# A change to a kernel

A Trainium2 kernel in raw Bass. Each change is traced through the code before it is run; then its result is given, and at the end why.

## The inputs

From the reference program:

~~~python
D_MODEL = 1024
BATCH = 1
SEQ = 256
DEPTH = 2
HEAD_DIM = 64
N_Q_HEADS = 8
N_KV_HEADS = 2
GQA_GROUP = N_Q_HEADS // N_KV_HEADS
WINDOW = 128
ROPE_THETA = 10000.0
RET_HEADS = 4
RET_QK_DIM = 128
RET_V_DIM = 2 * RET_QK_DIM
RET_CHUNK = 128
RET_THETA = 10000.0
D_FF = 4 * D_MODEL
EPS = 1e-6
ATT_Q = N_Q_HEADS * HEAD_DIM
ATT_KV = N_KV_HEADS * HEAD_DIM
RET_QK = RET_HEADS * RET_QK_DIM
RET_V = RET_HEADS * RET_V_DIM
SPLIT_SIZES = (ATT_Q, ATT_KV, ATT_KV, RET_QK, RET_QK, RET_V, RET_V, D_MODEL, D_MODEL)
W_IN = sum(SPLIT_SIZES)
SPLIT_POINTS = tuple(int(v) for v in np.cumsum(SPLIT_SIZES)[:-1])
ATT_WIDTH = D_MODEL // 2
HEAD_DIM_2 = 128
ATT_HEADS = ATT_WIDTH // HEAD_DIM_2
ROT_DIM = HEAD_DIM_2 // 4
ROPE_THETA_2 = 500000.0
MOBA_BLOCK = 256
MOBA_TOPK = 3
Q_CHUNK = 128
POOL_WIDTH = D_MODEL // 2
POOL_WINDOWS = (2, 4, 8, 16)
POOL_GROUPS = len(POOL_WINDOWS)
POOL_GROUP_W = POOL_WIDTH // POOL_GROUPS
EVEN_IN = 4 * ATT_WIDTH + 2 * POOL_WIDTH
S5_STATE = 64
def setup_inputs(seed=0):
    out = dict(first_inputs(seed))
    for name, value in second_inputs(seed + 1).items():
        if name != "x":
            out[name + "_2"] = value
    return out
def setup_inputs(seed=0):
    import zlib
    import numpy as np
    out = dict(_drawn_inputs(seed))
    spreads = {}
    factors = {'o_lam_re_2': 8.0,
     'o_b_re_2': 2.979,
     'o_b_im_2': 3.315,
     'o_c_re_2': 2.919,
     'o_c_im_2': 3.127,
     'o_glu_b_2': 8.0,
     'o_ln_b_2': 8.0}
    for name, (base, spread) in spreads.items():
        noise = np.random.default_rng([zlib.crc32(name.encode()), seed]).standard_normal(out[name].shape)
        drawn = base * np.exp(spread * noise) if base else spread * noise
        out[name] = jnp.asarray(drawn.astype(out[name].dtype))
    for name, factor in factors.items():
        out[name] = (out[name] * factor).astype(out[name].dtype)
    return out
~~~

## The kernel

This version passes the check below. Parts that the changes do not touch are left out, as marked.

~~~python
from contextlib import ExitStack
import concourse.bass as bass
import numpy as np
from concourse import mybir
F32 = mybir.dt.float32
F32R = mybir.dt.float32r
ALU = mybir.AluOpType
ACT = mybir.ActivationFunctionType
AX_X = mybir.AxisListType.X
P = 128
D = 1024
SEQ = 256
DEPTH = 2
T = SEQ // P
KD = D // P
COLS = 512
KP = 4
# ... lines 18 to 25 stand in the diff
PAIRS = Q_HEADS // 2
RET_HEADS = 4
RET_QK = 128
RET_V = 256
BLOCK = 32
BLOCKS = P // BLOCK
# ... lines 32 to 35 left out
POOL_PAD = 16
# ... lines 37 to 40 left out
HALF = 4
# ... lines 42 to 57 left out
W_IN_GROUPS = len(W_IN_START)
AKV_WIDTH = 256
PIECE_Y = 2 * W_IN_GROUPS
PIECE_B = (PIECE_Y, PIECE_Y + 3)
PIECE_A = (PIECE_Y + 2, PIECE_Y + 5)
PIECE_O = PIECE_Y + 6
PIECE_MLP = PIECE_O + 4
UP_AHEAD = 3
MLP_STEPS = [("up", f) for f in range(UP_AHEAD)]
for f in range(F_GROUPS):
    MLP_STEPS += [("down", f)] + ([("up", f + UP_AHEAD)] if f + UP_AHEAD < F_GROUPS else [])
UP_PIECE = [PIECE_MLP + 2 * MLP_STEPS.index(("up", f)) for f in range(F_GROUPS)]
# ... lines 70 to 73 left out
PIECES = PIECE_MLP + 4 * F_GROUPS
USE_YB = (W_IN_GROUPS, W_IN_GROUPS + 2)
USE_YA = (W_IN_GROUPS + 1, W_IN_GROUPS + 3)
USE_O = W_IN_GROUPS + 4
USE_UP = USE_O + 2
USES = USE_UP + F_GROUPS
# ... lines 80 to 94 left out
NORMS = 2 * DEPTH + 5
# ... lines 96 to 105 left out
SPLIT_RING = 3
AHEAD = 2
V_MIX, V_MLP, V_LRE, V_LIM, V_PSC, V_D, V_GLUB, V_LNG, V_LNB, V_SINK, V_DT, V_COLS = (
    0, 16, 32, 48, 64, 68, 72, 80, 84, 88, 104, 120)
PHASES = 2
X_PHASE, MLP_PHASE = range(PHASES)
KEPT_TABLES = ("ident", "minus_half", "odd_group_row", "odd_group_state", "stacked_eye")
LATE_TABLES = ("causal", "att2_cos", "att2_sin", "pool_first")
def shape_constants():
    f = np.float32
    part = np.arange(P)
# ... lines 117 to 133 left out
    before = np.where(part[None, :] > part[:, None], 0.0, NEG)
# ... lines 135 to 139 left out
    first = np.arange(POOL_PAD)
# ... lines 141 to 146 left out
    at, where = 0, {}
    order = list(KEPT_TABLES) + [n for n in tabs if n not in KEPT_TABLES + LATE_TABLES] + list(LATE_TABLES)
# ... lines 149 to 152 left out
def build_program(nc, ins, consts, where, out):
    ctx = ExitStack()
    with ctx:
        def sb(name, shape, dt=F32):
            return ctx.enter_context(nc.sbuf_tensor(name, shape, dt))
        def sem(name):
            return ctx.enter_context(nc.semaphore(name))
# ... lines 160 to 163 left out
        ident = tab("ident")
# ... lines 165 to 167 left out
        w_hi = sb("w_hi", [P, SPLIT_RING, KP, COLS], F32R)
        w_lo = sb("w_lo", [P, SPLIT_RING, KP, COLS], F32R)
# ... lines 170 to 172 left out
        hT_hi, hT_lo = hT[:, :, 0, :], hT[:, :, 1, :]
# ... lines 174 to 194 left out
        vec = sb("vec", [P, V_COLS])
# ... lines 196 to 199 left out
        mean = sb("mean", [P, NORMS, T])
        rstd = sb("rstd", [P, NORMS, T])
        half_rstd = sb("half_rstd", [P, DEPTH, T])
        rstd2 = sb("rstd2", [P, DEPTH, T])
# ... lines 204 to 297 left out
        u_rows = area(18432, T, 512)
        u_moved = area(17408, T * BLOCKS, COLS // BLOCKS)
        u_turned = area(16384, HALF, SEQ)
# ... lines 301 to 350 left out
        bank = ctx.enter_context(nc.psum_tensor("bank", [P, 8, 512], F32))
        OUT = [bank[:, 0, :], bank[:, 1, :]]
# ... lines 353 to 363 left out
        ROWS_T = [bank[:, i, :] for i in (6, 7, 3, 4)]
# ... lines 365 to 379 left out
        hi_ready = sem("hi_ready")
        lo_ready = sem("lo_ready")
        lo_pool_ready = sem("lo_pool_ready")
        piece_used = sem("piece_used")
        out0_done = sem("out0_done")
        pool_upper = sem("pool_upper")
        out_free = [sem(f"out_free{i}") for i in range(2)]
        step_ready = sem("step_ready")
        sq_done = [sem(f"sq_done{t}") for t in range(T)]
        mean_ready = sem("mean_ready")
# ... lines 390 to 399 left out
        turned = sem("turned")
        turned_hi = sem("turned_hi")
        turned_lo = sem("turned_lo")
# ... lines 403 to 435 left out
        rows_stored = sem("rows_stored")
        row_blocks = sem("row_blocks")
        blocks_turned = sem("blocks_turned")
        r_hi = sem("r_hi")
        r_lo = sem("r_lo")
        m_ready = sem("m_ready")
# ... lines 442 to 447 stand in the diff
        x_mlp = sem("x_mlp")
        down0_done = sem("down0_done")
        xg_ready = sem("xg_ready")
        final_scaled = sem("final_scaled")
# ... lines 452 to 508 left out
        class Order:
# ... lines 510 to 516 left out
            def link(self, ins):
                self.mark(ins)
                self.settle()
# ... lines 520 to 523 left out
        def square_piece(w, c, half):
            return w.rearrange("(k p) n -> p k n", p=P)[:, half * KP:half * KP + KP, c * COLS:(c + 1) * COLS]
# ... lines 526 to 542 left out
        def stat_count(n, t):
            if n in (2 * DEPTH + 2, 2 * DEPTH + 3):
                return T * (2 * DEPTH + 1) + 2 * t + n - 2 * DEPTH - 1
            return T * (n if n <= 2 * DEPTH else n - 1) + t + 1
# ... lines 547 to 553 left out
        def whole(eng, n, t):
            if t == 0:
                eng.wait_ge(out0_done, n + 1)
            else:
                eng.wait_ge(piece_used, last_piece(n) + 1)
# ... lines 559 to 607 left out
        def _(sp):
# ... lines 609 to 612 left out
            def load(piece):
                p = n[0]
                if p == 4:
                    sp.dma_start(vec[:, :], ins["vectors"]).then_inc(vec_landed, 16)
                    sp.dma_start(const[:, 0:FIRST_TABLES], consts[:, 0:FIRST_TABLES]).then_inc(ident_landed, 16)
                    for t in range(T):
                        sp.dma_start(x[:, t, :], ins["x"][0, t * P:(t + 1) * P, :]).then_inc(x_landed[t], 16)
                if p == 5:
                    sp.dma_start(const[:, FIRST_TABLES:TURN_TABLES], consts[:, FIRST_TABLES:TURN_TABLES]).then_inc(const_landed, 16)
                if p == 8:
                    sp.dma_start(const[:, TURN_TABLES:], consts[:, TURN_TABLES:]).then_inc(tables_landed, 16)
                    sp.dma_start(conv_w[:, :], ins["o_dw_2"]).then_inc(conv_w_landed, 16)
                if p == O_PIECE + 6:
                    sp.wait_ge(s5_mats, 5)
                elif RAW_SLOTS[p] in RAW_SLOTS[:p]:
                    piece_split(sp, raw_before(p))
                if p == 0:
                    first_part(0).then_inc(first_landed, 16)
                    first_part(1).then_inc(second_landed, 16)
                elif p == 2:
                    sp.dma_start(raw_at(2)[:, 0:KP // 2, :], piece[:, 0:KP // 2, :]).then_inc(third_landed, 16)
                    sp.dma_start(raw_at(2)[:, KP // 2:KP, :], piece[:, KP // 2:KP, :]).then_inc(raw_landed[RAW_SLOTS[2]], 16)
                elif p == 1:
                    first_part(2).then_inc(raw_landed[0], 16)
                    first_part(3).then_inc(raw_landed[1], 16)
                else:
                    sp.dma_start(raw_at(p)[:, :, 0:piece.shape[2]], piece).then_inc(raw_landed[RAW_SLOTS[p]], 16)
                n[0] += 1
# ... lines 641 to 646 left out
            def blocks_moved(l, piece):
# ... lines 648 to 675 left out
                if piece == 25:
                    sp.wait_ge(rows_stored, 16 * (STORES * l + T))
# ... lines 678 to 683 left out
                if piece == PIECE_O + 2:
# ... lines 685 to 687 left out
                    sp.wait_ge(rows_stored, 16 * (STORES * l + 2 * T))
# ... lines 689 to 692 left out
            def fetch_probs(l, i):
                n = l * PAIRS + i
                sp.wait_ge(p_stored, 16 * (n + 1))
                if n >= 2:
# ... lines 697 to 708 stand in the diff
            for l in range(DEPTH):
                for g in range(W_IN_GROUPS):
                    for half in range(2):
                        load(w_in_piece(l, g, half))
# ... lines 713 to 723 left out
                for i, (kind, f) in enumerate(MLP_STEPS):
                    if l == DEPTH - 1 and i == 2:
                        for t in range(T):
                            sp.wait_ge(out_free[t], l * USES + USE_UP)
                        sp.dma_start(g_final, ins["g_final"].partition_broadcast(P)).then_inc(g_first_landed, 16)
                        sp.dma_start(g_pre[0], ins["pre_norm_g_2"][0].partition_broadcast(P)).then_inc(g_first_landed, 16)
                        for b, w in enumerate(("o_c_re_2", "o_c_im_2")):
                            sp.dma_start(c_in[:, b, :, :], ins[w][0].rearrange("(s g) p o -> (g p) s o", g=2)).then_inc(s5_landed, 16)
                        for b, w in enumerate(("o_b_re_2", "o_b_im_2")):
                            sp.dma_start(b_in[:, b, :, :], ins[w][0].rearrange("(j g) i p -> (g i) j p", g=8)).then_inc(s5_landed, 16)
                    for c in range(2):
# ... lines 735 to 743 stand in the diff
            def store_qk2(i):
                sp.wait_ge(rope2_done, T * (i + 1))
                store_rows(qk2_bounce[i].rearrange("(t p) n -> p t n", p=P), (zq, zk)[i], rows2_stored[i])
            def fetch_qk2(i):
                sp.wait_ge(rows2_stored[i], 16)
                fetch_blocks(qk2_moved[i], qk2_bounce[i], rows2_blocks[i])
            for g in range(6):
# ... lines 751 to 759 left out
                if g == 1:
                    sp.wait_ge(piece_used, E_PIECE)
                    sp.dma_start(pool_w[:, :, :], ins["e_pool_w_2"][0].rearrange("g c d -> c g d")).then_inc(poolw_landed, 16)
# ... lines 763 to 809 left out
        def _(pe):
            def piece_ready(p):
                piece_split(pe, p)
            def out_ready(n, t):
                if n > 0:
                    pe.wait_ge(out_free[t], 1 if n == AQ else n)
            def products(parts, start, stop, shared=False, rows_hi=None, rows_lo=None):
                for i, (dst, a_hi, a_lo, b_hi, b_lo, rows_moving) in enumerate(parts):
                    first, last_one = start and i == 0, stop and i == len(parts) - 1
                    if rows_hi is not None:
                        rows_hi(i)
                    pe.matmul(dst, a_hi, b_hi, start=first, stop=False, skip_group_check=shared)
                    if rows_lo is None:
                        pe.matmul(dst, a_hi, b_lo, start=False, stop=False, skip_group_check=shared)
                        mm = pe.matmul(dst, a_lo, b_hi, start=False, stop=last_one, skip_group_check=shared)
                    elif rows_moving:
                        pe.matmul(dst, a_lo, b_hi, start=False, stop=False, skip_group_check=shared)
                    else:
                        pe.matmul(dst, a_hi, b_lo, start=False, stop=False, skip_group_check=shared)
                if rows_lo is not None:
                    for i, (dst, a_hi, a_lo, b_hi, b_lo, rows_moving) in enumerate(parts):
                        rows_lo(i)
                        last_one = stop and i == len(parts) - 1
                        if rows_moving:
                            mm = pe.matmul(dst, a_hi, b_lo, start=False, stop=last_one, skip_group_check=shared)
                        else:
                            mm = pe.matmul(dst, a_lo, b_hi, start=False, stop=last_one, skip_group_check=shared)
                return mm
            def products_upper(parts, p, start, stop, shared=False):
                for i, (dst, a_hi, a_lo, b_hi, b_lo, rows_moving) in enumerate(parts):
                    pe.matmul(dst, a_hi, b_hi, start=(start and i == 0), stop=False, skip_group_check=shared)
                    if rows_moving:
                        pe.matmul(dst, a_hi, b_lo, start=False, stop=False, skip_group_check=shared)
                    else:
                        pe.matmul(dst, a_lo, b_hi, start=False, stop=False, skip_group_check=shared)
                piece_ready(p)
                for i, (dst, a_hi, a_lo, b_hi, b_lo, rows_moving) in enumerate(parts):
                    last_one = stop and i == len(parts) - 1
                    if rows_moving:
                        mm = pe.matmul(dst, a_lo, b_hi, start=False, stop=last_one, skip_group_check=shared)
                    else:
                        mm = pe.matmul(dst, a_hi, b_lo, start=False, stop=last_one, skip_group_check=shared)
                return mm
# ... lines 853 to 856 left out
            def tokens_out(n, p0, pieces, in_hi, in_lo, width=COLS, turn=None, halves=(0, 1), rows_ready=None,
                           banks_free=None, between=None):
                for i in range(pieces):
# ... lines 860 to 867 left out
                    for t in range(T):
# ... lines 869 to 873 left out
                        k0 = halves[i] * KP
# ... lines 875 to 937 left out
                def part(rows, w, k, t, start=False, stop=False):
                    return pe.matmul(OUT[t], rows[:, k, tile(t)], w[:, k // KP, k % KP, :], start=start, stop=stop)
# ... lines 940 to 1025 left out
            def turn_rows(src, ready, need, groups=((0,), (1,), (2, 3)), tiles=range(T)):
                for banks in groups:
                    for t in tiles:
                        for i in banks:
                            pe.wait_ge(ready(t), need(t, i))
                            for k in (2 * i, 2 * i + 1):
                                c = (k % 2) * SEQ + t * P
                                last = pe.transpose(ROWS_T[i][:, c:c + P], src[:, t, k * P:(k + 1) * P], ident)
                            if t == T - 1:
                                last.then_inc(turned, 1)
# ... lines 1036 to 1098 left out
            def mixed_out(l):
                n, p = l * USES + USE_O, l * PIECES + PIECE_O
                def parts(i, t):
                    at, s = slice(t * P, (t + 1) * P), (p + i) % SPLIT_RING
                    return [(OUT[t], hT_hi[:, i * KP + kk, at], hT_lo[:, i * KP + kk, at], w_hi[:, s, kk, :], w_lo[:, s, kk, :], False)
                            for kk in range(KP)]
                def turned_half(ready):
                    return lambda i: pe.wait_ge(ready, 3 * l + 2 + i // 2) if i % 2 == 0 else None
                pe.wait_ge(hi_ready, p + 1)
# ... lines 1108 to 1111 left out
                for i in (2, 3):
                    for t in range(T):
                        pe.wait_ge(m_ready, 4 * l + T + t + 1)
                        for k in (2 * i, 2 * i + 1):
                            c = (k % 2) * SEQ + t * P
                            last = pe.transpose(ROWS_T[i][:, c:c + P], h[:, t, k * P:(k + 1) * P], ident)
                    last.then_inc(mix_turned, 1)
                out_ready(n, 1)
                products(parts(0, 1), True, False).then_inc(piece_used, 1)
                piece_ready(p + 1)
# ... lines 1122 to 1129 stand in the diff
                    last = pe.transpose(TILE_T[t][i][:, k * P:(k + 1) * P], h[:, t, (KP * i + k) * P:(KP * i + k + 1) * P], ident)
                last.then_inc(turned, 1)
            def turn_tile(m, t):
                for i in range(2):
# ... lines 1134 to 1140 stand in the diff
                        p = l * PIECES + DOWN_PIECE[f] + c
                        piece_ready(p)
                        s = p % SPLIT_RING
                        k0 = (f % 2) * HALF
                        parts = [(ACC[t][c], uT_hi[:, k0 + j, at], uT_lo[:, k0 + j, at], w_hi[:, s, j, :], w_lo[:, s, j, :], False)
                                 for j in range(HALF)]
                        if t == T - 1 and c == 1:
                            products(parts[:3], False, False)
                            turn_tile(0, 0)
                            products(parts[3:], False, True).then_inc(piece_used, 1)
                        else:
                            products(parts, False, True).then_inc(down0_done if t == 0 else piece_used, 1)
            def mixer_first(m, n, p):
                s = [(p + i) % SPLIT_RING for i in range(2)]
                at = [slice(t * P, (t + 1) * P) for t in range(T)]
                def part(w, a, i, t, first=False, last_one=False):
                    for k in range(KP):
                        last = pe.matmul(OUT[t], a[:, KP * i + k, at[t]], w[:, s[i], k, :], start=(first and k == 0),
                                         stop=(last_one and k == KP - 1))
                    return last
                for t in range(T):
# ... lines 1162 to 1166 left out
                    pe.wait_ge(turned_hi, tile_turns(m, t, 0))
# ... lines 1168 to 1184 left out
            def odd_first(n, p):
                s = [(p + i) % SPLIT_RING for i in range(2)]
                at = [slice(t * P, (t + 1) * P) for t in range(T)]
                def part(w, a, i, t, first=False, last_one=False, blocks=range(KP)):
                    for k in blocks:
                        last = pe.matmul(OUT[t], a[:, KP * i + k, at[t]], w[:, s[i], k, :], start=(first and k == 0),
                                         stop=(last_one and k == KP - 1))
                    return last
# ... lines 1193 to 1195 left out
                pe.wait_ge(turned_hi, tile_turns(1, 0, 0))
                part(w_hi, hT_hi, 0, 0, first=True)
                part(w_lo, hT_hi, 0, 0)
                pe.wait_ge(hi_ready, p + 2)
                pe.wait_ge(turned_hi, tile_turns(1, 0, 1))
                part(w_hi, hT_hi, 1, 0)
                pe.wait_ge(turned_lo, tile_turns(1, 0, 0))
                part(w_hi, hT_lo, 0, 0)
                pe.wait_ge(turned_lo, tile_turns(1, 0, 1))
# ... lines 1205 to 1209 left out
                pe.wait_ge(turned_hi, tile_turns(1, 1, 0))
                part(w_hi, hT_hi, 0, 1, first=True)
                part(w_lo, hT_hi, 0, 1)
                pe.wait_ge(turned_hi, tile_turns(1, 1, 1))
                part(w_hi, hT_hi, 1, 1)
                pe.wait_ge(turned_lo, tile_turns(1, 1, 0))
                part(w_hi, hT_lo, 0, 1).then_inc(piece_used, 1)
                piece_ready(p + 1)
                part(w_lo, hT_hi, 1, 0, last_one=True).then_inc(out0_done, 1)
                part(w_lo, hT_hi, 1, 1)
# ... lines 1220 to 1226 stand in the diff
                    s = p % SPLIT_RING
                    for t in range(T):
                        at = slice(t * P, (t + 1) * P)
                        k0 = (f % 2) * HALF
                        parts = [(ACC[t][c], uT_hi[:, k0 + j, at], uT_lo[:, k0 + j, at], w_hi[:, s, j, :], w_lo[:, s, j, :], False)
# ... lines 1232 to 1238 left out
                    last.then_inc(piece_used, 1)
            for l in range(DEPTH):
# ... lines 1241 to 1244 left out
                for g in range(W_IN_GROUPS):
# ... lines 1246 to 1248 left out
                    elif l or g:
                        tokens_out(l * USES + g, l * PIECES + 2 * g, 2, hT_hi, hT_lo,
                                   width=AKV_WIDTH if g == AKV else COLS, turn=PHASES * l + X_PHASE if g == 0 else None)
                    window(l, g)
                pe.wait_ge(r_hi, l + 1)
                pe.wait_ge(r_lo, l + 1)
                tokens_out(l * USES + USE_YB[0], l * PIECES + PIECE_B[0], 2, uT_hi, uT_lo, between=lambda: window(l, W_IN_GROUPS))
                pe.wait_ge(oT_lo, PAIRS * (l + 1))
                tokens_out(l * USES + USE_YA[0], l * PIECES + PIECE_A[0], 1, o_hi, o_lo)
# ... lines 1258 to 1266 stand in the diff
                        mlp_last(l)
                    else:
                        mlp_down(l, f)
            mixer_first(0, E_USE, E_PIECE)
            for g in range(1, 3):
                tokens_out(E_USE + g, E_PIECE + 2 * g, 2, hT_hi, hT_lo)
# ... lines 1273 to 1300 left out
            for t in range(T):
                out_ready(E_OUT_USE + 1, t)
                for i in range(2):
# ... lines 1304 to 1306 left out
                    k0, at = (1 - i) * KP, slice(t * P, (t + 1) * P)
# ... lines 1308 to 1425 left out
        def _(act):
            order = Order(act, act_order)
            copy = ACT.Copy
# ... lines 1429 to 1436 left out
            def step(p):
                split(p + AHEAD)
            def evacuate(n, dst, func=copy, scale=None, between=None, banks=OUT):
                for t in range(2):
# ... lines 1441 to 1444 left out
                    act.activation(d, banks[t][:, 0:int(np.prod(d.shape[1:]))] if len(d.shape) == 2 else
                                   banks[t].rearrange("p (a b) -> p a b", b=d.shape[2]),
                                   func, scale=1.0 if scale is None else scale(t)).then_inc(out_free[t], 1)
            def squares(n, t, c):
                act.activation(h[:, t, c * COLS:(c + 1) * COLS], x[:, t, c * COLS:(c + 1) * COLS], ACT.Square, scale=D ** -0.5,
                               accum_out=ssq[:, n, t, c:c + 1]).then_inc(sq_done[t], 1)
            def turn_hi(ph, gain=None, scale=1.0, banks=range(4)):
                for i in banks:
                    act.wait_ge(turned, 4 * (ph - 1) + i + 1)
                    if gain is None:
                        last = act.activation(hT_hi[:, 2 * i:2 * i + 2, :], ROWS_T[i].rearrange("p (k t) -> p k t", k=2), copy, scale=scale)
                    else:
                        for k in (2 * i, 2 * i + 1):
                            last = act.activation(hT_hi[:, k, :], ROWS_T[i][:, (k % 2) * SEQ:(k % 2 + 1) * SEQ], copy,
                                                  scale=vec[:, gain + k:gain + k + 1])
                    last.then_inc(turned_hi, 1)
# ... lines 1461 to 1522 left out
            def group_out(l, g):
# ... lines 1524 to 1528 left out
                if g == RQ:
                    for t in range(T):
                        if t and l:
                            step(l * PIECES + 2 * g + 1)
                        act.wait_ge(rstd_ready, stat_count(2 * l, t))
                        whole(act, n, t)
                        act.activation(z_ret[:, t, 0:512], OUT[t], copy, scale=full(t)).then_inc(out_free[t], 1)
# ... lines 1536 to 1542 left out
                elif g in (RV0, RV1):
                    at = slice((g - RV0) * COLS, (g - RV0 + 1) * COLS)
                    for t in range(T):
                        whole(act, n, t)
                        act.activation(z_rv[:, t, at], OUT[t], copy, scale=full(t)).then_inc(out_free[t], 1)
                        act.wait_ge(out_free[t], n + 1)
                        act.activation(rv_hi[:, t, at], z_rv[:, t, at], copy).then_inc(rv_hi_ready, 1)
                elif g in (RG0, RG1):
                    for t in range(T):
                        whole(act, n, t)
                        act.activation(rg_tanh[:, t, :], OUT[t], ACT.Tanh, scale=half(t)).then_inc(tanh_ready, 1)
                elif g in (GA0, GA1):
                    evacuate(n, lambda t: z_ga[:, t, (g - GA0) * COLS:(g - GA0 + 1) * COLS], ACT.Tanh, scale=half)
# ... lines 1556 to 1569 stand in the diff
                act.activation(uT_hi[:, k:k + HALF, :], u_turned, copy).then_inc(up_hi, 1)
            for l in range(DEPTH):
                p = l * PIECES
                if l:
                    turn_hi(PHASES * l + X_PHASE, gain=V_MIX + KD * l)
                    for t in range(T):
                        squares(2 * l, t, 1)
                for g in range(W_IN_GROUPS):
# ... lines 1578 to 1580 left out
                    if g == W_IN_GROUPS - 1:
                        act.wait_ge(blocks_turned, MOVES * l + 1)
                        act.activation(uT_hi[:, :, :], r_rows, copy).then_inc(r_hi, 1)
# ... lines 1584 to 1590 left out
                    step(p + PIECE_Y + i)
                act.wait_ge(blocks_turned, MOVES * l + 2)
                act.activation(hT_hi[:, 0:KP, :], m_rows, copy, scale=0.5).then_inc(m_hi, 1)
                step(p + PIECE_Y + 5)
                for i in (2, 3):
# ... lines 1596 to 1611 stand in the diff
                        step(p + PIECE_MLP + 2 * i + 1)
                    if kind == "up":
                        up_rows_out(l, f)
                    elif l == DEPTH - 1 and f in (F_GROUPS - 3, F_GROUPS - 2):
                        act.wait_ge(s5_angles, 2)
                        table = (s5_sin, s5_cos)[f - (F_GROUPS - 3)][:, :, :].rearrange("p s t -> p (s t)")
                        act.activation(table, table, ACT.Sin, scale=TWO_PI).then_inc(s5_tables, 1)
# ... lines 1619 to 1715 left out
            for m, (b, scale) in enumerate(((0, 1.0), (0, -1.0), (1, -1.0))):
                act.activation(c_mat[:, m, :, :].rearrange("p j c -> p (j c)"), c_pad[:, b, :, :].rearrange("p s o -> p (s o)"), copy,
                               scale=scale).then_inc(s5_mats, 1)
# ... lines 1719 to 1760 left out
            for b in range(2):
                act.wait_ge(ln_turned, b + 1)
                for j in (2 * b, 2 * b + 1):
                    last = act.activation(conv_act[:, j, :], bank[:, 4 + b, (j % 2) * SEQ:(j % 2 + 1) * SEQ], ACT.Silu,
                                          scale=vec[:, V_LNG + j:V_LNG + j + 1], bias=vec[:, V_LNB + j:V_LNB + j + 1])
# ... lines 1766 to 1778 left out
        def _(dve):
# ... lines 1780 to 1788 left out
            def step(p):
                split(p + AHEAD)
            def row_mean(n, t):
                dve.wait_ge(sq_done[t], 2 * n + 2)
                dve.scalar_tensor_tensor(out=mean[:, n, t:t + 1], in0=ssq[:, n, t, 0:1], scalar=EPS, in1=ssq[:, n, t, 1:2],
                                         op0=ALU.add, op1=ALU.add).then_inc(mean_ready, 1)
            def turn_lo(ph, gain=None, scale=1.0, banks=range(4)):
                for i in banks:
                    dve.wait_ge(turned_hi, 4 * ph + i + 1)
                    for k in (2 * i, 2 * i + 1):
                        last = dve.scalar_tensor_tensor(
                            out=hT_lo[:, k, :], in0=ROWS_T[i][:, (k % 2) * SEQ:(k % 2 + 1) * SEQ],
                            scalar=scale if gain is None else vec[:, gain + k:gain + k + 1],
                            in1=hT_hi[:, k, :].bitcast(F32), op0=ALU.mult, op1=ALU.subtract)
                    last.then_inc(turned_lo, 1)
# ... lines 1804 to 1935 left out
            def window(l, g):
# ... lines 1937 to 1958 left out
                for i in VALUES_IN.get(g, ()):
                    dve.wait_ge(oT_hi, l * PAIRS + i + 1)
                    dve.tensor_tensor(o_lo[:, i, :], PV[i], o_hi[:, i, :].bitcast(F32), ALU.subtract)\
                       .then_inc(oT_lo, 1)
                if SCORES_AT <= g < SCORES_AT + PAIRS:
                    softmax(l, g - SCORES_AT, between=lambda: beside_exp(l, g))
            def gated(c, z, n, t):
                whole(dve, n, t)
                at = slice(c * COLS, (c + 1) * COLS)
# ... lines 1968 to 1989 stand in the diff
                half, stage = divmod(part, 5)
                tiles = range(half * S5_TILES // 2, (half + 1) * S5_TILES // 2)
                at = slice(tiles[0], tiles[-1] + 1)
                sin, cos, tmp = (v[:, at, :].rearrange("p s t -> p (s t)") for v in (s5_sin, s5_cos, s5_tmp))
# ... lines 1994 to 2016 left out
            def final_means(t):
                dve.wait_ge(sq_done[t], 2 * (fin + 1) + 2)
                first, second = mean[:, fin, t:t + 1], mean[:, fin + 1, t:t + 1]
# ... lines 2020 to 2036 left out
            for l in range(DEPTH):
# ... lines 2038 to 2088 left out
                def mixed(c):
                    n = l * USES + USE_YA[c]
                    at = slice(c * COLS, (c + 1) * COLS)
                    for t in range(T):
                        gated(c, z_ga, n, t)
                        dve.wait_ge(out_free[t], n + 1)
# ... lines 2095 to 2098 left out
                        dve.tensor_tensor(*parts, ALU.add).then_inc(m_ready, 1)
# ... lines 2100 to 2110 left out
                dve.wait_ge(row_blocks, 16 * BLOCKS * (MOVES * l + 2))
                turn_blocks(m_rows, m_moved, KP).then_inc(blocks_turned, 1)
                dve.wait_ge(m_hi, 3 * l + 1)
                dve.scalar_tensor_tensor(out=hT_lo[:, 0:KP, :], in0=m_rows, scalar=0.5, in1=hT_hi[:, 0:KP, :].bitcast(F32),
                                         op0=ALU.mult, op1=ALU.subtract).then_inc(m_lo, 1)
                mixed(1)
                step(p + PIECE_Y + 5)
                for i in (2, 3):
                    dve.wait_ge(m_hi, 3 * l + i)
                    for k in (2 * i, 2 * i + 1):
                        last = dve.scalar_tensor_tensor(
# ... lines 2122 to 2140 stand in the diff
                        up_rows_turn(l, moved[1])
                    step(p + PIECE_MLP + 2 * i + 1)
                    if moved is not None and moved[0] == "up":
                        up_rows_lower(l, moved[1])
                    if kind == "up":
# ... lines 2146 to 2148 left out
                if l < DEPTH - 1:
                    for c in range(2):
                        step(p + DOWN_PIECE[F_GROUPS - 1] + c)
                        for t in range(T):
                            if t == 0:
                                dve.wait_ge(down0_done, 2 * l + c + 1)
                            else:
                                dve.wait_ge(piece_used, p + DOWN_PIECE[F_GROUPS - 1] + c + 1)
# ... lines 2157 to 2612 left out
    parts = [np.asarray(inputs[name]).reshape(-1, P).T for name in PACKED[:9]]
    parts.append(np.broadcast_to(np.asarray(inputs["sinks"]).reshape(1, -1), (P, DEPTH * Q_HEADS)))
    parts.append(np.repeat(np.asarray(inputs["o_log_dt_2"]).reshape(S5_TILES, 2), S5_STATE, axis=1).T)
    return np.ascontiguousarray(np.concatenate(parts, axis=1))
# ... lines 2617 to 2619 left out
    parts = []
    for i, (xs, ws) in enumerate(FIRST_PARTS):
        blocks = [rows[:, k] for k in xs] + [w[:, k] for k in ws]
        if i == 0:
            blocks.insert(0, np.asarray(g_mix)[0].reshape(KD, P).T)
        parts.append(np.concatenate(blocks, axis=1).reshape(-1))
# ... lines 2626 to 2630 left out
    arrays, ins = {}, {}
# ... lines 2632 to 2641 left out
        ins[name] = nc.dram_tensor(f"in_{name}", a.shape, mybir.dt.from_np(a.dtype), kind="ExternalInput").ap()
# ... lines 2643 to 2649 left out
~~~

## The check

Each version is built for the chip and then run in the instruction-level simulator with its race detector on. The run must end, and the outputs must be finite and agree with the reference within bounds. A version can fail by a data race, a semaphore race, a deadlock, NaN or inf, wrong values, a read of memory that it has not written, or a refusal by the build. The simulator fills memory that was never written with NaN and refuses most reads of bytes that still belong to an earlier tile.

## Change 1, to the kernel above

~~~diff
--- before.py
+++ after.py
@@ -18,8 +18,10 @@
 EPS = 1e-6
 FF = 4 * D
 F_GROUPS = FF // COLS
-MOVES = 2 + F_GROUPS
-STORES = 2 * T + F_GROUPS
+ROWS_MOVED = 1 + F_GROUPS
+MOVES = 2 + ROWS_MOVED
+STORES = 2 * T + ROWS_MOVED
+X_ROWS = -1
 HEAD = 64
 Q_HEADS = 8
 KV_HEADS = 2
@@ -442,6 +444,7 @@
         mix_turned = sem("mix_turned")
         m_hi = sem("m_hi")
         m_lo = sem("m_lo")
+        x_copied = sem("x_copied")
         up_half = sem("up_half")
         up_hi = sem("up_hi")
         up_lo = sem("up_lo")
@@ -697,12 +700,15 @@
                     sp.wait_ge(probsT_ready, n - 1)
                 fetch_blocks(p_moved[n % 2], p_bounce[i], p_blocks)
             def store_up(l, g):
-                for t in range(T):
-                    sp.wait_ge(out_free[t], l * USES + USE_UP + g + 1)
+                if g == X_ROWS:
+                    sp.wait_ge(x_copied, T * (l + 1))
+                else:
+                    for t in range(T):
+                        sp.wait_ge(out_free[t], l * USES + USE_UP + g + 1)
                 store_rows(u_bounce[g % 2].rearrange("(t p) n -> p t n", p=P), u_rows, rows_stored)
             def fetch_up(l, g):
-                sp.wait_ge(rows_stored, 16 * (STORES * l + 2 * T + g + 1))
-                sp.wait_ge(blocks_turned, MOVES * l + 2 + g)
+                sp.wait_ge(rows_stored, 16 * (STORES * l + 2 * T + g + 2))
+                sp.wait_ge(blocks_turned, MOVES * l + 2 + g + 1)
                 fetch_blocks(u_moved, u_bounce[g % 2], row_blocks)
             def row_blocks_piece(w, c, half):
                 return w.rearrange("(p k) n -> p k n", p=P)[:, half * KP:half * KP + KP, c * COLS:(c + 1) * COLS]
@@ -735,9 +741,12 @@
                         if kind == "down":
                             load(square_piece(ins["w_down"][l, f * COLS:(f + 1) * COLS, :], c, 0))
                         else:
-                            load(square_piece(ins["w_up"][l], f, c))
+                            load(square_piece(ins["w_up"][l], f, 1 - c if f == 0 else c))
                         if c == 0 and i >= 4 and MLP_STEPS[i - 4][0] == "up":
                             fetch_up(l, MLP_STEPS[i - 4][1])
+                    if i == 1:
+                        store_up(l, X_ROWS)
+                        fetch_up(l, X_ROWS)
                     if i >= 3 and MLP_STEPS[i - 3][0] == "up":
                         store_up(l, MLP_STEPS[i - 3][1])
                 fetch_up(l, F_GROUPS - 1)
@@ -1122,8 +1131,64 @@
                 products(parts(1, 0), False, True, rows_hi=turned_half(m_hi), rows_lo=turned_half(m_lo)).then_inc(out0_done, 1)
                 products(parts(1, 1), False, True).then_inc(piece_used, 1)
             def mlp_up(l, f):
-                tokens_out(l * USES + USE_UP + f, l * PIECES + UP_PIECE[f], 2, hT_hi, hT_lo,
-                           turn=PHASES * l + MLP_PHASE if f == 0 else None)
+                tokens_out(l * USES + USE_UP + f, l * PIECES + UP_PIECE[f], 2, hT_hi, hT_lo)
+            def turn_columns(l, t):
+                pe.wait_ge(out_free[t], l * USES + USE_O + 2)
+                for i in (2, 3):
+                    for k in (2 * i, 2 * i + 1):
+                        c = (k % 2) * SEQ + t * P
+                        last = pe.transpose(ROWS_T[i][:, c:c + P], x[:, t, k * P:(k + 1) * P], ident)
+                    last.then_inc(turned, 1)
+            def mixed_last(l):
+                n, p = l * USES + USE_O + 1, l * PIECES + PIECE_O + 2
+                def parts(i, t):
+                    at, s = slice(t * P, (t + 1) * P), (p + i) % SPLIT_RING
+                    return [(OUT[t], hT_hi[:, i * KP + kk, at], hT_lo[:, i * KP + kk, at], w_hi[:, s, kk, :], w_lo[:, s, kk, :], False)
+                            for kk in range(KP)]
+                pe.wait_ge(hi_ready, p + 1)
+                out_ready(n, 0)
+                products_upper(parts(0, 0), p, True, False)
+                out_ready(n, 1)
+                products(parts(0, 1), True, False).then_inc(piece_used, 1)
+                pe.wait_ge(hi_ready, p + 2)
+                products_upper(parts(1, 0), p + 1, False, True).then_inc(out0_done, 1)
+                second = parts(1, 1)
+                products(second[:2], False, False)
+                turn_columns(l, 0)
+                products(second[2:], False, True).then_inc(piece_used, 1)
+            def mlp_first(l):
+                n, p, turns = l * USES + USE_UP, l * PIECES + UP_PIECE[0], 4 * (PHASES * l + MLP_PHASE)
+                def part(w, a, i, t, first=False, last_one=False, blocks=range(KP)):
+                    at, k0, s = slice(t * P, (t + 1) * P), (1 - i) * KP, (p + i) % SPLIT_RING
+                    for kk in blocks:
+                        last = pe.matmul(OUT[t], a[:, k0 + kk, at], w[:, s, kk, :], start=(first and kk == 0),
+                                         stop=(last_one and kk == KP - 1))
+                    return last
+                for t in range(T):
+                    out_ready(n, t)
+                    if t == 0:
+                        pe.wait_ge(hi_ready, p + 1)
+                    for b in range(2):
+                        pe.wait_ge(turned_hi, turns + 2 * t + b + 1)
+                        part(w_hi, hT_hi, 0, t, first=True, blocks=(2 * b, 2 * b + 1))
+                    if t == 0:
+                        piece_ready(p)
+                    part(w_lo, hT_hi, 0, t)
+                    if t == 0:
+                        turn_columns(l, 1)
+                    pe.wait_ge(turned_lo, turns + 2 * t + 2)
+                    last = part(w_hi, hT_lo, 0, t)
+                last.then_inc(piece_used, 1)
+                pe.wait_ge(hi_ready, p + 2)
+                pe.wait_ge(up_hi, l * ROWS_MOVED + 1)
+                part(w_hi, hT_hi, 1, 0)
+                pe.wait_ge(up_lo, l * ROWS_MOVED + 1)
+                part(w_hi, hT_lo, 1, 0)
+                piece_ready(p + 1)
+                part(w_lo, hT_hi, 1, 0, last_one=True).then_inc(out0_done, 1)
+                part(w_hi, hT_hi, 1, 1)
+                part(w_hi, hT_lo, 1, 1)
+                part(w_lo, hT_hi, 1, 1, last_one=True).then_inc(piece_used, 1)
             def turn_half(m, t, i):
                 pe.wait_ge(h_ready, 2 * T * m + 2 * t + i + 1)
                 for k in range(KP):
@@ -1134,7 +1199,7 @@
                     turn_half(m, t, i)
             def mlp_last(l):
                 f = F_GROUPS - 1
-                pe.wait_ge(up_lo, l * F_GROUPS + f + 1)
+                pe.wait_ge(up_lo, l * ROWS_MOVED + f + 2)
                 for t in range(T):
                     at = slice(t * P, (t + 1) * P)
                     for c in range(2):
@@ -1220,7 +1285,7 @@
                 pe.wait_ge(turned_lo, tile_turns(1, 1, 1))
                 part(w_hi, hT_lo, 1, 1, last_one=True).then_inc(piece_used, 1)
             def mlp_down(l, f):
-                pe.wait_ge(up_lo, l * F_GROUPS + f + 1)
+                pe.wait_ge(up_lo, l * ROWS_MOVED + f + 2)
                 for c in range(2):
                     p = l * PIECES + DOWN_PIECE[f] + c
                     pe.wait_ge(hi_ready, p + 1)
@@ -1258,9 +1323,9 @@
                 tokens_out(l * USES + USE_YB[1], l * PIECES + PIECE_B[1], 2, uT_hi, uT_lo)
                 tokens_out(l * USES + USE_YA[1], l * PIECES + PIECE_A[1], 1, o_hi, o_lo)
                 mixed_out(l)
-                tokens_out(l * USES + USE_O + 1, l * PIECES + PIECE_O + 2, 2, hT_hi, hT_lo)
-                turn_rows(x, lambda t: out_free[t], lambda t, i: l * USES + USE_O + i // 2 + 1)
-                for kind, f in MLP_STEPS:
+                mixed_last(l)
+                mlp_first(l)
+                for kind, f in MLP_STEPS[1:]:
                     if kind == "up":
                         mlp_up(l, f)
                     elif l == DEPTH - 1 and f == F_GROUPS - 1:
@@ -1556,14 +1621,21 @@
                 else:
                     evacuate(n, lambda t: z_gb[:, t, (g - GB0) * COLS:(g - GB0 + 1) * COLS], ACT.Tanh, scale=half,
                              between=(lambda: step(l * PIECES + 2 * GB0 + 1)) if g == GB0 else None)
+            def columns_hi(l, t):
+                for b in range(2):
+                    act.wait_ge(turned, 4 * (PHASES * l + MLP_PHASE - 1) + 2 * t + b + 1)
+                    for k in (KP + 2 * b, KP + 2 * b + 1):
+                        c = (k % 2) * SEQ + t * P
+                        last = act.activation(hT_hi[:, k, t * P:(t + 1) * P], ROWS_T[2 + b][:, c:c + P], copy,
+                                              scale=vec[:, V_MLP + KD * l + k:V_MLP + KD * l + k + 1])
+                    last.then_inc(turned_hi, 1)
             def up_rows_out(l, f):
-                if f >= 2:
-                    act.wait_ge(up_lo, l * F_GROUPS + (f if f >= UP_AHEAD else f - 1))
+                act.wait_ge(up_lo, l * ROWS_MOVED + 1 + (f if f >= UP_AHEAD else max(f - 1, 0)))
                 for t in range(T):
                     whole(act, l * USES + USE_UP + f, t)
                     act.activation(relu_buf[:, t, :], OUT[t], ACT.Relu).then_inc(up_half, 1)
             def up_rows_upper(l, f):
-                act.wait_ge(blocks_turned, MOVES * l + 2 + f + 1)
+                act.wait_ge(blocks_turned, MOVES * l + 2 + f + 2)
                 if f >= 2:
                     act.wait_ge(piece_used, l * PIECES + DOWN_PIECE[f - 2] + 2)
                 k = (f % 2) * HALF
@@ -1596,16 +1668,30 @@
                     act.wait_ge(mix_turned, 2 * l + i - 1)
                     act.activation(hT_hi[:, 2 * i:2 * i + 2, :], ROWS_T[i].rearrange("p (k t) -> p k t", k=2), copy, scale=0.5)\
                        .then_inc(m_hi, 1)
-                for c in range(2):
-                    step(p + PIECE_O + 2 * c)
-                    step(p + PIECE_O + 2 * c + 1)
-                    if c == 1:
-                        turn_hi(PHASES * l + MLP_PHASE, gain=V_MLP + KD * l)
-                    for t in range(T):
-                        act.wait_ge(out_free[t], l * USES + USE_O + c + 1)
-                        squares(2 * l + 1, t, c)
+                step(p + PIECE_O)
+                step(p + PIECE_O + 1)
+                act.wait_ge(rows_stored, 16 * (STORES * l + 2 * T))
+                for t in range(T):
+                    act.wait_ge(out_free[t], l * USES + USE_O + 1)
+                    act.activation(u_rows[:, t, :].rearrange("p (b s f) -> p s b f", b=BLOCKS, f=BLOCK),
+                                   x[:, t, 0:COLS].rearrange("p (s b f) -> p s b f", b=BLOCKS, f=BLOCK), copy).then_inc(x_copied, 1)
+                for t in range(T):
+                    squares(2 * l + 1, t, 0)
+                step(p + PIECE_O + 2)
+                step(p + PIECE_O + 3)
+                columns_hi(l, 0)
+                step(p + PIECE_MLP)
+                columns_hi(l, 1)
+                act.wait_ge(blocks_turned, MOVES * l + 2 + 1)
+                for k in range(KP):
+                    last = act.activation(hT_hi[:, k, :], u_turned[:, k, :], copy, scale=vec[:, V_MLP + KD * l + k:V_MLP + KD * l + k + 1])
+                last.then_inc(up_hi, 1)
+                for t in range(T):
+                    act.wait_ge(out_free[t], l * USES + USE_O + 2)
+                    squares(2 * l + 1, t, 1)
                 for i, (kind, f) in enumerate(MLP_STEPS):
-                    step(p + PIECE_MLP + 2 * i)
+                    if i:
+                        step(p + PIECE_MLP + 2 * i)
                     if i >= 2 and MLP_STEPS[i - 2][0] == "up":
                         up_rows_upper(l, MLP_STEPS[i - 2][1])
                     if l < DEPTH - 1 or i < len(MLP_STEPS) - 1:
@@ -1968,22 +2054,22 @@
                 dve.scalar_tensor_tensor(out=z[:, t, at], in0=z[:, t, at], scalar=1.0, in1=OUT[t],
                                          op0=ALU.add, op1=ALU.mult).then_inc(out_free[t], 1)
             def up_rows_square(l, f):
-                if f:
-                    dve.wait_ge(rows_stored, 16 * (STORES * l + 2 * T + f))
+                if f >= 0:
+                    dve.wait_ge(rows_stored, 16 * (STORES * l + 2 * T + f + 1))
                 for t in range(T):
                     dve.wait_ge(up_half, 2 * (l * F_GROUPS + f) + t + 1)
                     z, u = (v.rearrange("p (s b f) -> p s b f", b=BLOCKS, f=BLOCK) for v in (OUT[t], relu_buf[:, t, :]))
                     dve.tensor_tensor(u_rows[:, t, :].rearrange("p (b s f) -> p s b f", b=BLOCKS, f=BLOCK), u, z, ALU.mult)\
                        .then_inc(out_free[t], 1)
             def up_rows_turn(l, f):
-                dve.wait_ge(row_blocks, 16 * BLOCKS * (MOVES * l + 2 + f + 1))
-                if f:
-                    dve.wait_ge(up_lo, l * F_GROUPS + f)
-                for t in range(T):
+                dve.wait_ge(row_blocks, 16 * BLOCKS * (MOVES * l + 2 + f + 2))
+                if l or f != X_ROWS:
+                    dve.wait_ge(up_lo, l * ROWS_MOVED + f + 1)
+                for t in range(T if f != X_ROWS else 0):
                     dve.wait_ge(out_free[t], l * USES + USE_UP + (f if f >= UP_AHEAD - 1 else f + 1) + 1)
                 turn_blocks(u_turned, u_moved, HALF).then_inc(blocks_turned, 1)
             def up_rows_lower(l, f):
-                dve.wait_ge(up_hi, l * F_GROUPS + f + 1)
+                dve.wait_ge(up_hi, l * ROWS_MOVED + f + 2)
                 k = (f % 2) * HALF
                 dve.tensor_tensor(uT_lo[:, k:k + HALF, :], u_turned, uT_hi[:, k:k + HALF, :].bitcast(F32), ALU.subtract)                   .then_inc(up_lo, 1)
             def state_angles(part):
@@ -2122,19 +2208,43 @@
                             out=hT_lo[:, k, :], in0=ROWS_T[i][:, (k % 2) * SEQ:(k % 2 + 1) * SEQ], scalar=0.5,
                             in1=hT_hi[:, k, :].bitcast(F32), op0=ALU.mult, op1=ALU.subtract)
                     last.then_inc(m_lo, 1)
-                for c in range(2):
-                    step(p + PIECE_O + 2 * c)
-                    step(p + PIECE_O + 2 * c + 1)
-                    for t in range(T):
-                        whole(dve, l * USES + USE_O + c, t)
-                        at = slice(c * COLS, (c + 1) * COLS)
-                        dve.tensor_tensor(x[:, t, at], OUT[t], x[:, t, at], ALU.add).then_inc(out_free[t], 1)
-                turn_lo(PHASES * l + MLP_PHASE, gain=V_MLP + KD * l)
+                def add_mixed(c, t):
+                    whole(dve, l * USES + USE_O + c, t)
+                    at = slice(c * COLS, (c + 1) * COLS)
+                    dve.tensor_tensor(x[:, t, at], OUT[t], x[:, t, at], ALU.add).then_inc(out_free[t], 1)
+                def columns_lo(t):
+                    for b in range(2):
+                        dve.wait_ge(turned_hi, 4 * (PHASES * l + MLP_PHASE) + 2 * t + b + 1)
+                        for k in (KP + 2 * b, KP + 2 * b + 1):
+                            c = (k % 2) * SEQ + t * P
+                            last = dve.scalar_tensor_tensor(
+                                out=hT_lo[:, k, t * P:(t + 1) * P], in0=ROWS_T[2 + b][:, c:c + P],
+                                scalar=vec[:, V_MLP + KD * l + k:V_MLP + KD * l + k + 1],
+                                in1=hT_hi[:, k, t * P:(t + 1) * P].bitcast(F32), op0=ALU.mult, op1=ALU.subtract)
+                        last.then_inc(turned_lo, 1)
+                step(p + PIECE_O)
+                step(p + PIECE_O + 1)
                 for t in range(T):
-                    row_mean(2 * l + 1, t)
-                dve.wait_ge(mean_ready, stat_count(2 * l + 1, T - 1))
-                order.link(dve.reciprocal(rstd2[:, l, :], mean[:, 2 * l + 1, :]))
+                    add_mixed(0, t)
+                step(p + PIECE_O + 2)
+                add_mixed(1, 0)
+                step(p + PIECE_O + 3)
+                add_mixed(1, 1)
+                columns_lo(0)
+                up_rows_turn(l, X_ROWS)
+                columns_lo(1)
+                dve.wait_ge(up_hi, l * ROWS_MOVED + 1)
+                for k in range(KP):
+                    last = dve.scalar_tensor_tensor(out=hT_lo[:, k, :], in0=u_turned[:, k, :],
+                                                    scalar=vec[:, V_MLP + KD * l + k:V_MLP + KD * l + k + 1],
+                                                    in1=hT_hi[:, k, :].bitcast(F32), op0=ALU.mult, op1=ALU.subtract)
+                last.then_inc(up_lo, 1)
                 for i, (kind, f) in enumerate(MLP_STEPS[:-1]):
+                    if i == 1:
+                        for t in range(T):
+                            row_mean(2 * l + 1, t)
+                        dve.wait_ge(mean_ready, stat_count(2 * l + 1, T - 1))
+                        order.link(dve.reciprocal(rstd2[:, l, :], mean[:, 2 * l + 1, :]))
                     step(p + PIECE_MLP + 2 * i)
                     moved = MLP_STEPS[i - 2] if i >= 2 else None
                     if moved is not None and moved[0] == "up":
~~~

### Trace

1. Hunks in order.
- Constants: ROWS_MOVED = 9, MOVES = 11, STORES = 13, X_ROWS = -1.
- New semaphore x_copied.
- SP: store_up and fetch_up gain a move -1, with counts shifted by one. The pieces of w_up group 0 load upper half first. An X_ROWS store and fetch run after step 1's loads.
- PE: mlp_up loses its turn. New turn_columns (banks 3 and 4), mixed_last, mlp_first. The up_lo waits shift, and the call list changes.
- ACT: new columns_hi, shifted waits, x copied into u_rows, hT_hi[0:4] filled from u_turned, squares reordered.
- DVE: shifted waits, add_mixed, columns_lo, hT_lo[0:4] filled from u_turned. row_mean and the reciprocal move to i == 1.

2. Do the move counts agree? For l=0 the X store takes rows_stored from 16*4 to 16*5, and fetch_up(-1) waits 16*(4-1+2) = 80. Its blocks_turned wait is 2-1+1 = 2. up_rows_turn(-1) waits row_blocks 64*(2-1+2) = 64*3 and raises blocks_turned to 3. ACT waits `MOVES * l + 2 + 1` = 3. For f=0: store to 96, fetch waits 96 and blocks 3, row_blocks 64*4, up_rows_upper waits 4. For f=7: row_blocks 64*11 and blocks_turned 11 = MOVES. For l=1, X needs row_blocks 64*14 and blocks_turned rises from 13 to 14. Consistent.

3. up_hi and up_lo: X gives 1, f gives f+2, the total is 9. up_rows_lower(0) waits up_hi 2, and mlp_down(0) waits up_lo 2. mlp_last waits 9l+9. up_rows_out waits 1, 1, 2 for f=0,1,2, and 1+f from f=3. Those values are the old ones raised by one, plus one new wait for X. DVE produces up_lo 1 before its MLP loop, so up_rows_out(0) cannot block for ever. up_half still counts only the 8 real groups, matching `2 * (l * F_GROUPS + f)`.

4. Is u_rows reused too early? ACT waits rows_stored 16*(13l+4), then out_free[t] >= USE_O+1, then copies. That out_free comes from DVE after all its mixed work. up_rows_square(0) waits rows_stored 16*(13l+5), the X store. u_bounce[-1 % 2] is u_bounce[1], next stored for f=1. That store waits for out_free of f=1, which DVE raises only after up_rows_turn(-1) saw the fetch complete. u_moved is refilled for f=0 only after blocks_turned 3. The area tenants left out cannot be checked beyond that.

5. Does SP stall the chain? The X store waits x_copied = 2(l+1). ACT reaches it after step(PIECE_O+1). The loads before it wait on splits of earlier raw pieces. RAW_SLOTS is left out, but even a reuse distance of two would need only the split of PIECE_MLP+1. step(PIECE_O+3) makes that split on both engines, and nothing ahead of it needs X_ROWS. No cycle.

6. Weight pieces: group 0 loads `1 - c`, so piece p holds k blocks 4..7. mlp_first uses `k0 = (1 - i) * KP`: i=0 gives 4, i=1 gives 0. Matches. piece_used rises once for p and once for p+1, and out0_done once. OUT[0] and OUT[1] start at kk=0 of the first part and stop at kk=3 of the last w_lo part. Each bank is restarted only after out_ready(USE_UP, t).

7. Ring: ACT step(PIECE_MLP) splits MLP+2 into the slot of O+3, free at the end of mixed_last. That end needs turn_columns(l, 0), which waits out_free[0] = USE_O+2 from add_mixed(1, 0), which needs out0_done, already issued. DVE step(PIECE_O+3) needs only O+2 used, issued in mixed_last's first half. Closes.

8. hT overwrites. columns_hi(0) writes hT_hi[4..7, tile 0] after `turned`. The transposes follow parts(1, 0) on PE, where matmuls complete in order per the Trainium skill's page on TensorE. The remaining parts(1, 1) read tile 1 only. columns_hi(1) waits for transposes issued after mixed_last. hT[0:4] was last read by parts(0, *), also earlier. On the read side, turned_hi is waited at turns+1..4, turned_lo at turns+2 and turns+4, then up_hi and up_lo. All reads of hT are covered.

9. `turned` counts: ph=1 for l=0 waits 1, 2 for tile 0 and 3, 4 for tile 1. turn_columns increments once per i, twice per tile. The per-phase total of 4 is kept, so the next X phase still fits.

10. Banks 3 and 4 against the earlier mix transposes: mixed_out's products take m_lo 3l+3 before mixed_last, so DVE and ACT finished their reads there. Closes for tile 0.

11. Banks 3 and 4 between tile 0 and tile 1. ROWS_T[2] and ROWS_T[3] hold tile 0 at columns 0..127 and 256..383, and tile 1 at 128..255 and 384..511. Both tiles share each bank and all four quadrants. Does anything order tile 1's transposes after all reads of tile 0?
 ACT: mlp_first waits turned_hi turns+1 and turns+2 before `turn_columns(l, 1)`, so columns_hi(0) has finished.
 DVE: columns_lo(0) reads `in0=ROWS_T[2 + b][:, c:c + P]` and signals turned_lo turns+1 and turns+2. PE's `pe.wait_ge(turned_lo, turns + 2 * t + 2)` stands after turn_columns(l, 1) for t=0.
 Other waits before it: piece_ready(p) is met by DVE's split in step(PIECE_O+2), before columns_lo(0). `out_free[1] >= USE_O + 2` comes from add_mixed(1, 1), also before columns_lo(0). out_ready and hi_ready say nothing about it.
 The DVE reads of tile 0 and the PE writes of tile 1 are therefore unordered in banks 3 and 4.

12. Do disjoint columns excuse this? The Trainium skill's PSUM page says no: TensorE writing and VectorE reading one bank × quadrant collide even at disjoint columns, and the rule is to guard by bank × quadrant. By time, PE has six 512-column products between its last turned_hi wait and the transposes, counting two for b=1 and four for w_lo, while DVE has about four 128-column operations. DVE will often be done first, but that is luck and not an order. The old turn_rows signalled `turned` for a bank only at t == T-1, after both tiles, so no reader ran beside a writer in it.

13. Tile 1's readers: columns_hi(1) and columns_lo(1) follow `turned` and turned_hi. PE next touches such a bank in mlp_down, after up_lo 9l+2, which DVE raises after columns_lo(1). ACT and DVE within one bank are chained by turned_hi. Closes.

14. Statistics: row_mean(2l+1, t) at i=1 waits sq_done 2n+2. ACT issues both squares before its loop, so it is met. The reciprocal waits mean_ready and still precedes the next norm.

15. Weighing: counts, piece order, hT reuse and progress all close, and operands are legal (PSUM or SBUF into SBUF for ACT and DVE). The one fault is step 11, the missing wait between columns_lo(0) and turn_columns(l, 1), a PSUM bank conflict first met at l=0. It is absent only by timing, so a detector that goes by order and by bank should report it. One that compares bytes or actual overlap might not. The forecast is a race on banks 3 and 4.

Verdict before the run: it fails with a data race (chance of passing: 35 in 100).

### Result

The version failed with a data race.

~~~text
PsumBankConflict: PSUM bank conflict (core 0): PE WRITE(bank) and the earlier DVE READ(bank) both use PSUM bank 3, partitions 0-31, and nothing orders them: the earlier instruction is DVE instruction #198 and engine PE is only synchronized with DVE instructions through #196.
Prior Instruction I-7767 : DVE TensorScalarPtr out=[dt.float32r@hT_set+2816:[[4096, 128], [1, 128]]] in=[dt.float32@bank_set+1792:[[4096, 128], [1, 128]], dt.float32@vec_set+21:[[120, 128], [1, 1]], dt.float32@hT_set+2560:[[4096, 128], [1, 128]]] op0=AluOpType.mult reverse0=False op1=AluOpType.subtract reverse1=False apply_transpose=False is_tensor_scalar_addr=False is_scalar_tensor_tensor=True is_tensor_tensor_scan=False negate_second_output=False  update:S[turned_lo]++1
Current Instruction I-1861 :  PE Matmult wait:S[out_free1]>=18 out=[dt.float32@bank_set+1664:[[4096, 128], [1, 128]]] in=[dt.float32@const_set:[[2984, 128], [1, 128]], dt.float32@x_sb_set+1536:[[2048, 128], [1, 128]]] start_tensor_calc=True stop_tensor_calc=True is_transpose=True tile_size=(128, 128) tile_position=(0, 0) 
~~~

## Trying a fix

Step 11 found it. At l=0, DVE #198, `columns_lo(0)` with k=5, reads bank 3; the PE transpose is `turn_columns(l, 1)` with k=4, waiting only `out_free1` >= 18. DVE is known through #196. The `turned_lo` wait must precede the call.

~~~diff
--- before.py
+++ after.py
@@ -1175,7 +1175,7 @@
                         piece_ready(p)
                     part(w_lo, hT_hi, 0, t)
+                    pe.wait_ge(turned_lo, turns + 2 * t + 2)
                     if t == 0:
                         turn_columns(l, 1)
-                    pe.wait_ge(turned_lo, turns + 2 * t + 2)
                     last = part(w_hi, hT_lo, 0, t)
                 last.then_inc(piece_used, 1)
~~~

For t=0 the wait for turns + 2 covers both `columns_lo(0)` groups, so banks 3 and 4 are free before tile 1 is transposed. No count changes. `columns_lo(0)` needs nothing from `turn_columns(l, 1)`, so no cycle arises. What remains is a second fault hidden by the first, most likely in the left-out tenants of the areas under `u_rows`, `u_moved` and `u_turned`, now used earlier. A pass is likelier. Chance of passing: 82 in 100.

The patched version passed the check.

The run confirms that the `turned_lo` wait ahead of `turn_columns(l, 1)` closes the reported conflict; the patched version was not run on a chip. It cures the fault and gives up only the overlap of those transposes, and of `columns_hi(1)` behind them, with `columns_lo(0)`. By the code, calling `turn_columns(l, 1)` after `part(w_hi, hT_lo, 0, t)` would also do; that was not run. The forecast's area tenants rested on left-out lines.

## Why change 1 failed

The deciding rule is in the message and the Trainium skill's PSUM page: a TensorE write and a VectorE access to one bank × quadrant must be ordered, even at disjoint columns. Before the change, `turn_rows` raised `turned` only at `t == T - 1`, so no reader started between the two tiles.

On a chip an actual overlap raises the collision error and can corrupt the read; whether they overlap in time was not run.

The trace in hindsight. Steps 11 and 12 decided it: the first listed PE's waits before `turn_columns(l, 1)`, the second supplied the bank rule.

Step 3 is false in "plus one new wait for X": the old guard was `if f >= 2`, so two waits are new, for f=0 and f=1, both for value 1 at l=0.

Step 13 is false in "ACT and DVE within one bank are chained by turned_hi": that wait puts DVE after ACT, but not ACT's tile 1 reads after DVE's tile 0 reads. In the failing version `columns_hi(1)` on ACT waits for `turned` from `turn_columns(l, 1)`, and no printed wait puts it after `columns_lo(0)`, so ACT's tile 1 reads and DVE's tile 0 reads of banks 3 and 4 are unordered as well, and reads by two engines in one bank × quadrant collide too. Step 15's "The one fault is step 11" therefore missed this second pair, which the message does not report. In the patched version PE raises `turned` for tile 1 only after `columns_lo(0)`, so the same wait orders that pair too.

Step 12's "DVE will often be done first" was a guess: PE waits for `add_mixed(1, 1)`, directly ahead of `columns_lo(0)` on DVE. Step 5 on the raw slots, step 4 on the area tenants and step 13 on where PE next touches the banks rested on left-out lines.

The result settles step 15's doubt: the detector judges accesses by two engines to PSUM, as here, by bank and order, not by bytes.

To carry over. When a transpose batch over several tiles is split so that one tile's readers start before the next tile's writes, check that the writer waits for every reading engine of any shared PSUM bank, the low-part reader as well as the high-part one, even where the columns are disjoint.
